# A change to a kernel

A Trainium2 kernel in Tile for eight cores. Each change is traced through the code before it is run; then its result is given, and at the end why.

## The inputs

From the reference program:

~~~python
D_MODEL = 2048
BATCH = 1
SEQ = 256
DEPTH = 2
PLE_DIM = 256
D_FF = 4 * D_MODEL
EPS = 1e-6
SB_HEADS = 8
SB_HEAD_DIM = D_MODEL // (2 * SB_HEADS)
SB_BLOCK = 128
SB_W = SB_HEADS * SB_HEAD_DIM
GLA_HEADS = 8
GLA_DV = D_MODEL // (2 * GLA_HEADS)
GLA_DK = GLA_DV // 2
GLA_GATE_RANK = 16
GLA_TAU = 16.0
GLA_CHUNK = 64
GLA_K = GLA_HEADS * GLA_DK
GLA_V = GLA_HEADS * GLA_DV
AB_SPLITS = [SB_W, 2 * SB_W, 3 * SB_W, 3 * SB_W + GLA_K, 3 * SB_W + 2 * GLA_K,
             3 * SB_W + 2 * GLA_K + GLA_V, 3 * SB_W + 2 * GLA_K + GLA_V + GLA_GATE_RANK]
AB_IN = 3 * SB_W + 2 * GLA_K + 2 * GLA_V + GLA_GATE_RANK
AB_OUT = SB_W + GLA_V
SSD_INNER = 2 * D_MODEL
SSD_HEAD_DIM = 64
SSD_HEADS = SSD_INNER // SSD_HEAD_DIM
SSD_GROUPS = 8
SSD_STATE = 128
SSD_CONV = 4
SSD_CHUNK = 128
SSD_BC = SSD_GROUPS * SSD_STATE
SSD_CONV_DIM = SSD_INNER + 2 * SSD_BC
SSD_IN = SSD_INNER + SSD_CONV_DIM + SSD_HEADS
kernel_name = "hybrid_stickbreak_gla_ssd_block"
F32 = jnp.float32
~~~

The reference program's inputs, by name, type and shape, before any split over the cores:

~~~text
x: bfloat16 [1, 256, 2048]
p: bfloat16 [2, 1, 256, 256]
norm_mix: bfloat16 [2, 2048]
norm_mlp: bfloat16 [2, 2048]
ab_w_in: bfloat16 [1, 2048, 6160]
ab_w_gate_up: bfloat16 [1, 16, 512]
ab_b_gate: bfloat16 [1, 512]
ab_gla_norm: bfloat16 [1, 128]
ab_w_out: bfloat16 [1, 2048, 2048]
ssd_w_in: bfloat16 [1, 2048, 10304]
ssd_conv_w: bfloat16 [1, 4, 6144]
ssd_conv_b: bfloat16 [1, 6144]
ssd_dt_bias: bfloat16 [1, 64]
ssd_a_log: bfloat16 [1, 64]
ssd_d: bfloat16 [1, 64]
ssd_norm: bfloat16 [1, 4096]
ssd_w_out: bfloat16 [1, 4096, 2048]
mlp_w_up: bfloat16 [2, 2048, 8192]
mlp_w_down: bfloat16 [2, 8192, 2048]
ple_w_proj: bfloat16 [2, 256, 2048]
ple_w_gate: bfloat16 [2, 2048, 2048]
final_norm: bfloat16 [2048]
~~~

## The kernel

This version passes the check below. Parts that the changes do not touch are left out, as marked.

~~~python
from contextlib import ExitStack
import concourse.bass as bass
from concourse import mybir
BF = mybir.dt.bfloat16
F32 = mybir.dt.float32
AF = mybir.ActivationFunctionType
OP = mybir.AluOpType
AX = mybir.AxisListType
C8 = ("core_a", "core_b", "hbm")
GROUPS = [list(range(8))]
D = 2048
EPS = 1e-6
def input_shard_spec():
    return {
        "norm_mlp": (None, C8),
        "ab_w_gate_up": (None, None, C8),
        "ab_b_gate": (None, C8),
        "ab_w_out": (None, None, C8),
        "ssd_dt_bias": (None, C8),
# ... lines 20 to 28 stand in the diff
    }
def kernel(tc, ins, outs):
    nc = tc.nc
    V, S, P, T = nc.vector, nc.scalar, nc.gpsimd, nc.tensor
    out = outs[0]
    es = ExitStack()
    with es:
        cp = es.enter_context(tc.tile_pool(name="const", bufs=1))
        wp = es.enter_context(tc.tile_pool(name="wts", bufs=1))
        ap = es.enter_context(tc.tile_pool(name="act", bufs=2))
        ph1 = ExitStack()
        a1 = ph1.enter_context(tc.tile_pool(name="ph1", bufs=2))
        pp = es.enter_context(tc.tile_pool(name="psum", bufs=8, space=bass.MemoryType.PSUM))
        def psum(shape, dt=F32):
            return pp.tile(shape, dt, name="ps", tag="ps")
        def bc(ap_, shape):
            return ap_.to_broadcast(shape)
        def rcv_tile(w=256):
            big_ = ap.tile([128, 8 * 258], BF, name="rcv", tag="rcv", bufs=4)
            return big_[:, 0:8 * w].rearrange("p (r f) -> p r f", r=8)
# ... lines 49 to 51 left out
        def wdma(out_ap, in_ap, depth=4):
            i = nc.sync.dma_start(out=out_ap, in_=in_ap)
            if gate_on[0] is not None:
                tc.add_manual_dep(i.ins, gate_on[0].ins.name,
                                  mybir.DependencyInfo(mybir.DependencyClass.Sync, mybir.DependencyReason.DATA),
                                  reason="weights behind the exchanges")
                gate_on[0] = None
            if len(chain) >= depth:
                tc.add_manual_dep(i.ins, chain[-depth].ins.name,
                                  mybir.DependencyInfo(mybir.DependencyClass.Sync, mybir.DependencyReason.DATA),
                                  reason="pace weight loads")
            chain.append(i)
            return i
        gate_on = [None]
        def rowsrc(a):
            return a.rearrange("(k p) c -> p k c", p=128)
        def sdma(out_ap, in_ap):
            nc.sync.dma_start(out=out_ap, in_=in_ap)
        def load_blk(shape, tag, src, kstep, cstep, bufs=None, name=None, depth=4, depth2=None):
            w = wp.tile(shape, BF, name=name or tag, tag=tag, bufs=bufs)
            for c in range(0, shape[2], cstep):
                for k in range(0, shape[1], kstep):
                    wdma(w[:, k:k + kstep, c:c + cstep], src[:, k:k + kstep, c:c + cstep],
                         depth2 if depth2 and 2 * c >= shape[2] else depth)
            return w
        def xload(t):
# ... lines 78 to 84 stand in the diff
        sdma(g0r[16:17, :], ins["ab_gla_norm"][:, :])
        xs.append(xload(1))
        pid = nc.sync.partition_id()
        win = wp.tile([128, 16, 784], BF, name="win", tag="W1")
        wsrc = ins["ab_w_in"][0].rearrange("(k p) c -> p k c", p=128)
        GQ, GK, GV, GL, SQ, SK, GO, SV = 0, 64, 128, 256, 272, 400, 528, 656
        wdma(win[:, :, GL:GL + 16], wsrc[:, :, 5120:5136], 3)
        wdma(win[:, :, GK:GK + 64], wsrc[:, :, bass.ds(pid * 64 + 3584, 64)], 3)
        wdma(win[:, :, GV:GV + 128], wsrc[:, :, bass.ds(pid * 128 + 4096, 128)], 3)
        wgu = cp.tile([32, 64], BF, name="wgu")
        sdma(wgu[0:16, :], ins["ab_w_gate_up"][0])
        sdma(wgu[16:17, :], ins["ab_b_gate"][:, :])
        wdma(win[:, :, GQ:GQ + 64], wsrc[:, :, bass.ds(pid * 64 + 3072, 64)], 3)
        wdma(win[:, :, SQ:SQ + 128], wsrc[:, :, bass.ds(pid * 128, 128)], 3)
        xo = []
        for t in range(2):
            xo_t = a1.tile([128, 256], BF, name="xo_t")
            sdma(xo_t[:], ins["x"][0, t * 128:(t + 1) * 128, bass.ds(pid * 256, 256)])
            xo.append(xo_t)
        wdma(win[:, :, SK:SK + 128], wsrc[:, :, bass.ds(pid * 128 + 1024, 128)], 3)
        prm = cp.tile([64, 128], BF, name="prm")
        V.memset(prm[:], 0.0)
        sdma(prm[16:20, :], ins["norm_mlp"].rearrange("l (j p) -> (l j) p", p=128))
        sdma(prm[20:22, :], ins["norm_mix"][1, bass.ds(pid * 256, 256)].rearrange("(j p) -> j p", p=128))
        wdma(win[:, :, GO:GO + 128], wsrc[:, :, bass.ds(pid * 128 + 5136, 128)], 3)
        sdma(prm[23:27, :], ins["ssd_norm"][0].rearrange("(j p) -> j p", p=128))
        cw = ins["ssd_conv_w"][0]
        for k in range(2):
            sdma(prm[27 + k * 6:31 + k * 6, :], cw[k, bass.ds(pid * 512, 512)].rearrange("(j p) -> j p", p=128))
        wdma(win[:, :, SV:SV + 128], wsrc[:, :, bass.ds(pid * 128 + 2048, 128)], 3)
        for k in range(2, 4):
# ... lines 116 to 122 stand in the diff
        cbv = ins["ssd_conv_b"][0]
        sdma(prm[51:55, :], cbv[bass.ds(pid * 512, 512)].rearrange("(j p) -> j p", p=128))
        sdma(prm[55:56, :], cbv[bass.ds(pid * 128 + 4096, 128)].rearrange("(j p) -> j p", p=128))
# ... lines 126 to 132 stand in the diff
        sdma(wproj[:], ins["ple_w_proj"].rearrange("l (k p) c -> p l k c", p=128))
        up = [None, None]
        dn = [None, None]
        wg = [None, None]
        up[0] = load_blk([128, 16, 1024], "up", rowsrc(ins["mlp_w_up"][0]), 4, 256, depth2=2)
        rows_b = cp.tile([128, 24], BF, name="rows_b")
        sdma(rows_b[:, 0:8], ins["ssd_dt_bias"][0].partition_broadcast(128))
        sdma(rows_b[:, 8:16], ins["ssd_a_log"][0].partition_broadcast(128))
# ... lines 141 to 148 stand in the diff
        identf = cp.tile([128, 128], F32, name="identf")
        P.memset(identf[:], 0.0)
        aff(identf[:], [[-1, 128]], OP.not_equal, 1.0, 0, 1)
        identb = cp.tile([128, 128], BF, name="identb")
        V.tensor_copy(identb[:], identf[:])
        onesf = cp.tile([128, 128], F32, name="onesf")
        V.memset(onesf[:], 1.0)
        onesb = cp.tile([128, 128], BF, name="onesb")
        V.memset(onesb[:], 1.0)
        neghalf = cp.tile([128, 1], F32, name="neghalf")
        V.memset(neghalf[:], -0.5)
        ge_rc = cp.tile([128, 128], F32, name="ge_rc")
        P.memset(ge_rc[:], 1.0)
        aff(ge_rc[:], [[-1, 128]], OP.is_ge, 0.0, 0, 1)
        le_rc = cp.tile([128, 128], F32, name="le_rc")
        P.memset(le_rc[:], 1.0)
# ... lines 165 to 169 left out
        V.memset(sgn[0:64, :], 1.0)
        V.memset(sgn[64:128, :], -1.0)
        qsc = cp.tile([128, 1], F32, name="qsc")
        V.memset(qsc[0:64, :], 0.125)
        V.memset(qsc[64:128, :], 1.0)
        ga = a1.tile([32, 256], BF, name="ga", bufs=1)
        V.memset(ga[:], 1.0)
        ke = a1.tile([128, 3, 64], BF, name="ke", bufs=1)
        V.memset(ke[:], 0.0)
        g0T = cp.tile([128, 32], F32, name="g0T")
        pps = psum([128, 32], BF)
        T.transpose(pps[:, 0:17], g0r[0:17, :], identb[0:17, 0:17])
        V.tensor_copy(g0T[:, 0:17], pps[:, 0:17])
        xT = a1.tile([128, 16, 256], BF, name="xT", bufs=1)
        h = [None, None]
        r0, sss = [], []
# ... lines 186 to 192 stand in the diff
                ps = psum([128, 4, 128], BF)
                for k in range(4):
                    kk = q * 4 + k
                    T.transpose(ps[:, k, :], xs[t][:, kk * 128:(kk + 1) * 128], identb[:])
                if q != 3:
                    V.tensor_tensor(out=xT[:, q * 4:(q + 1) * 4, t * 128:(t + 1) * 128], in0=ps[:],
                                    in1=bc(g0T[:, q * 4:(q + 1) * 4].unsqueeze(2), [128, 4, 128]), op=OP.mult)
                else:
                    for k in range(4):
                        S.activation(xT[:, 12 + k, t * 128:(t + 1) * 128], ps[:, k, :], AF.Copy, scale=g0T[:, 12 + k:13 + k])
        for t in range(2):
            ss = sss[t]
            V.tensor_scalar(out=ss[:], in0=ss[:], scalar1=1.0 / D, scalar2=EPS, op0=OP.mult, op1=OP.add)
            r_ = ap.tile([128, 1], F32, name="r0")
            P.tensor_tensor(out=r_[:], in0=ss[:], in1=neghalf[:], op=OP.pow)
            r0.append(r_)
        big = cp.tile([128, 128], BF, name="big")
        V.tensor_scalar(out=big[:], in0=ge_rc[:], scalar1=1e30, scalar2=None, op0=OP.mult)
        nbig = cp.tile([128, 128], BF, name="nbig")
        V.tensor_scalar(out=nbig[:], in0=ge_rc[:], scalar1=-1e30, scalar2=None, op0=OP.mult)
        lebd = cp.tile([128, 128], F32, name="lebd")
        V.tensor_copy(lebd[:], le_rc[:])
        V.memset(lebd[0:64, 64:128], 0.0)
        gtbd = cp.tile([128, 128], F32, name="gtbd")
        V.tensor_copy(gtbd[:], gt_rc[:])
        V.memset(gtbd[64:128, 0:64], 0.0)
        cumT = cp.tile([128, 128], F32, name="cumT")
        V.tensor_scalar(out=cumT[:], in0=lebd[:], scalar1=-1.0 / 16, scalar2=None, op0=OP.mult)
        sfxT = cp.tile([128, 128], F32, name="sfxT")
        V.tensor_scalar(out=sfxT[:], in0=gtbd[:], scalar1=-1.0 / 16, scalar2=None, op0=OP.mult)
        le8 = cp.tile([128, 128], F32, name="le8")
        V.tensor_scalar(out=le8[:], in0=le_rc[:], scalar1=0.125, scalar2=None, op0=OP.mult)
        turn = {}
        def lane(key, n):
# ... lines 227 to 237 stand in the diff
            dst = ap.tile([128, 8, 1], F32, name="statg", bufs=4)
            with tc.collective(replica_groups=GROUPS, shared_outs=[dst[:]], sems=1, stream=lane(f"s{t}", 2)) as cc:
                inc = cc.remote_dma_broadcast_einops(dst[:], src[:], remote_sem=cc.sems[0], repeat="R p f -> S p R f")
                cc.wait_inc(cc.sems[0], inc, acquire=[dst[:]])
            return dst
        h1_mark = [None]
        def tok_stat(src):
            sq = ap.tile([128, 2, 128], BF, name="sqh", bufs=1)
            h1_mark[0] = S.activation(sq[:], src[:], AF.Square)
            ps = psum([128, 1])
            for j in range(2):
                T.matmul(ps[:], lhsT=sq[:, j, :], rhs=onesb[:, 0:1], start=(j == 0), stop=(j == 1))
            st = ap.tile([128, 1], F32, name="st", bufs=4)
            V.tensor_copy(st[:], ps[:])
            return st
        def rstd_tok(statg, n, power):
            s = ap.tile([128, 1], F32, name="rs_s", bufs=4)
            V.tensor_reduce(out=s[:], in_=statg[:, :, 0], axis=AX.X, op=OP.add)
            V.tensor_scalar(out=s[:], in0=s[:], scalar1=1.0 / n, scalar2=EPS, op0=OP.mult, op1=OP.add)
# ... lines 257 to 262 left out
        def spread(r):
            return spread_mm(spread_dg(r))
# ... lines 265 to 268 left out
        def spread_mm(dg):
            ps = psum([128, 128])
            T.matmul(ps[:], lhsT=onesf[:], rhs=dg[:], start=True, stop=True)
            rb = ap.tile([128, 128], F32, name="rb", bufs=3)
            S.copy(rb[:], ps[:])
            return rb
# ... lines 275 to 288 left out
        for t in range(2):
# ... lines 290 to 294 left out
            vg.append(v_)
            pst_.append(ps)
        psx = psum([128, 2, 128], BF)
        for t in range(2):
            T.transpose(psx[0:16, t, :], gl_s[:, t, :], identb[:])
# ... lines 300 to 310 left out
        V.tensor_scalar(out=mm[:], in0=psg[:], scalar1=-40.0, scalar2=None, op0=OP.max)
# ... lines 312 to 317 left out
        S.copy(rb0[:], psr[:].rearrange("p t f -> p (t f)"))
# ... lines 319 to 328 left out
        V.scalar_tensor_tensor(out=sqT[:], in0=psSQ[:], scalar=sc, in1=rb0[:], op0=OP.mult, op1=OP.mult)
        V.tensor_scalar(out=nsqT[:], in0=sqT[:], scalar1=-1.0, scalar2=None, op0=OP.mult)
# ... lines 331 to 335 left out
        V.scalar_tensor_tensor(out=egr[:], in0=egq[:], scalar=qsc[:], in1=rb0[:], op0=OP.mult, op1=OP.mult)
# ... lines 337 to 339 left out
        V.tensor_tensor(out=qd[:], in0=psq[0:64, :], in1=egr[0:64, :], op=OP.mult)
        ki = a1.tile([64, 256], BF, name="g_ki", bufs=1)
        V.tensor_tensor(out=ki[:], in0=psq[64:128, :], in1=egr[64:128, :], op=OP.mult)
# ... lines 343 to 346 left out
        V.tensor_tensor(out=skT[:], in0=psSK[:], in1=rb0[:], op=OP.mult)
        QK = [(0, 0), (1, 0), (1, 1)]
        zp = psum([128, 3, 128])
        for i, (q, b) in enumerate(QK):
            T.matmul(zp[:, i, :], lhsT=skT[:, tks[b]], rhs=sqT[:, tks[q]], start=True, stop=(b != q))
            if b == q:
                T.matmul(zp[:, i, :], lhsT=identb[:], rhs=nbig[:], start=False, stop=True)
        sp = a1.tile([128, 3, 128], F32, name="s_sp", bufs=1)
        V.tensor_scalar(out=sp[:], in0=zp[:], scalar1=40.0, scalar2=None, op0=OP.min)
# ... lines 356 to 364 left out
        V.tensor_tensor(out=scT[:], in0=scp[:], in1=bc(lebd[:].unsqueeze(1), V2), op=OP.mult)
        st_b = a1.tile([64, 3, 128], BF, name="g_stb", bufs=1)
        V.tensor_tensor(out=sp[:], in0=zp[:], in1=sp[:], op=OP.max)
        state = None
        for c in range(3):
# ... lines 370 to 372 left out
            else:
                V.scalar_tensor_tensor(out=ns[:], in0=state[:], scalar=egq[0:64, c * 64 + 63:c * 64 + 64],
                                       in1=dst_[0:64, c, :], op0=OP.mult, op1=OP.add)
            S.copy(st_b[:, c, :], ns[:])
# ... lines 377 to 386 left out
        S.activation(sq[:], og[:], AF.Square)
        cps = psum([128, 3, 128])
        for i, (q, b) in enumerate(QK):
            T.matmul(cps[:, i, :], lhsT=skT[:, tks[b]], rhs=nsqT[:, tks[q]], start=True, stop=False)
            if b == q:
                T.matmul(cps[:, i, :], lhsT=identb[:], rhs=big[:], start=False, stop=False)
# ... lines 393 to 398 left out
        V.tensor_scalar(out=rr[:], in0=rrp[:], scalar1=1.0 / 128, scalar2=EPS, op0=OP.mult, op1=OP.add)
# ... lines 400 to 402 left out
        V.tensor_tensor(out=ogn[:], in0=og[:], in1=rr[:], op=OP.mult)
# ... lines 404 to 406 left out
        V.tensor_tensor(out=gg[:], in0=psGO[:], in1=rb0[:], op=OP.mult)
        m1 = a1.tile([128, 256], F32, name="go_m", bufs=1)
        V.tensor_scalar(out=m1[:], in0=gg[:], scalar1=-40.0, scalar2=None, op0=OP.max)
# ... lines 410 to 414 left out
        for t in range(2):
# ... lines 416 to 419 left out
            sv.append(v_)
        V.scalar_tensor_tensor(out=m1[:], in0=gg[:], scalar=g0T[:, 16:17], in1=m1[:], op0=OP.mult, op1=OP.mult)
        pays = []
        for t in range(2):
            pay = ap.tile([128, 258], BF, name="pay", tag="pay", bufs=4)[:, 0:256]
            V.tensor_tensor(out=pay[:, 128:256], in0=ogn[:, tks[t]], in1=m1[:, tks[t]], op=OP.mult)
            pays.append(pay)
        ops = psum([128, 2, 128])
        for t in range(2):
            bl = [i for i, (q, b) in enumerate(QK) if q == t]
            for i in bl:
                T.matmul(ops[:, t, :], lhsT=sv[QK[i][1]][:], rhs=w_[:, i, :], start=(i == bl[0]), stop=(i == bl[-1]))
        for t in range(2):
            V.tensor_copy(pays[t][:, 0:128], ops[:, t, :])
            og_ = rcv_tile()
            gather(t, og_, pays[t])
            hg.append(og_)
# ... lines 437 to 439 left out
        T.transpose(pps[:], prm[:], identb[0:64, 0:64])
        V.tensor_copy(prmT[:], pps[:])
        for t in range(2):
            ps = psum([128, 2, 128], BF)
            for j in range(2):
                T.transpose(ps[:, j, :], xo[t][:, j * 128:(j + 1) * 128], identb[:])
            h[t] = ap.tile([128, 2, 128], F32, name="h", tag="h", bufs=4)
            S.copy(h[t][:], ps[:])
# ... lines 448 to 451 left out
        for l in range(2):
            ps = psum([128, 2, 256], BF)
            for t in range(2):
                for k in range(2):
                    T.transpose(ps[:, k, tks[t]], ptok[:, l, t, k * 128:(k + 1) * 128], identb[:])
            pT = a1.tile([128, 2, 256], BF, name="pT")
            S.copy(pT[:], ps[:])
            pTs.append(pT)
# ... lines 460 to 475 left out
        def send(t, pay):
            rc = rcv_tile()
            gather(t, rc, pay)
            rcv[t] = rc
        def new_pay():
            return ap.tile([128, 258], BF, name="pay", tag="pay", bufs=4)[:, 0:256]
        def jf(x):
            return x.rearrange("p (j f) -> p j f", j=2)
        def send_stat(t):
            stg[t] = gather_stat(t, tok_stat(h[t]))
        rcv = [None, None]
        stg = [None, None]
        for t in range(2):
            ps = psum([128, 2, 128])
            for m in range(2):
                for k in range(16):
                    T.matmul(ps[:, m, :], lhsT=wout[:, k, m * 128:(m + 1) * 128],
                             rhs=hg[t][:, k % 8, (k // 8) * 128:(k // 8 + 1) * 128], start=(k == 0), stop=(k == 15))
            pay = new_pay()
            for j in range(2):
                V.scalar_tensor_tensor(out=pay[:, j * 128:(j + 1) * 128], in0=ps[:, j, :], scalar=prmT[:, 16 + j:17 + j],
                                       in1=hgm[t][:, j, :], op0=OP.mult, op1=OP.add)
            send(t, pay)
            hn = ap.tile([128, 2, 128], F32, name="h", tag="h", bufs=4)
            V.tensor_tensor(out=hn[:], in0=ps[:], in1=h[t][:], op=OP.add)
            h[t] = hn
        for t in range(2):
            send_stat(t)
        ph1.close()
        a2 = es.enter_context(tc.tile_pool(name="ph2", bufs=1, reuse_waits="tile"))
        ssi = wp.tile([128, 16, 776], BF, name="ssi", tag="W1")
        ssrc = ins["ssd_w_in"][0].rearrange("(k p) c -> p k c", p=128)
        XC, BC_, CC, DT = 0, 512, 640, 768
        wdma(ssi[:, :, DT:DT + 8], ssrc[:, :, bass.ds(pid * 8 + 10240, 8)])
        for q in range(8):
            ks = slice(q * 2, q * 2 + 2)
            wdma(ssi[:, ks, XC:XC + 512], ssrc[:, ks, bass.ds(pid * 512 + 4096, 512)])
        for c0, s0 in ((BC_, 8192), (CC, 9216)):
            for k in range(0, 16, 4):
# ... lines 515 to 539 stand in the diff
            a = act[t]
            for b in banks:
                ps = psum([128, 4, 128])
                for m in range(4):
                    mm_ = b * 4 + m
                    if m == 2 and between is not None:
                        between()
                    for k in range(16):
                        T.matmul(ps[:, m, :], lhsT=up[l][:, k, mm_ * 128:(mm_ + 1) * 128],
                                 rhs=rcv[t][:, k // 2, (k % 2) * 128:(k % 2 + 1) * 128], start=(k == 0), stop=(k == 15))
# ... lines 550 to 589 stand in the diff
                hgm[t] = ap.tile([128, 2, 128], F32, name="hgm")
                for j in range(2):
                    V.tensor_scalar(out=hgm[t][:, j, :], in0=hq_[:, j, :], scalar1=prmT[:, 20 + j:21 + j], scalar2=None,
                                    op0=OP.mult)
            else:
                pst = psum([128, 2, 128])
                for j in range(2):
                    T.transpose(pst[:, j, :], hq_[:, j, :], identf[:])
                hqt = ap.tile([128, 256], F32, name="hqt", tag="h", bufs=4)
                V.tensor_tensor(out=hqt[:], in0=pst[:].rearrange("p j f -> p (j f)"), in1=hppt[:, t, :], op=OP.add)
                hq[t] = hqt
        gate_mark = [None]
        def ple_gate(t):
            ps = psum([128, 2, 128])
            for m in range(2):
                for k in range(16):
                    T.matmul(ps[:, m, :], lhsT=wg[0][:, k, m * 128:(m + 1) * 128],
                             rhs=rcv[t][:, k // 2, (k % 2) * 128:(k % 2 + 1) * 128], start=(k == 0), stop=(k == 15))
            th = ap.tile([128, 2, 128], F32, name="th", tag="thrg", bufs=1)
            gate_mark[0] = S.activation(th[:], ps[:], AF.Tanh, scale=0.5)
            pay = new_pay()
            tg = ap.tile([128, 2, 128], F32, name="tg", bufs=1)
            V.tensor_tensor(out=tg[:], in0=th[:], in1=hppg[:, :, tks[t]], op=OP.mult)
            V.tensor_tensor(out=jf(pay[:]), in0=tg[:], in1=hgm[t][:], op=OP.add)
            send(t, pay)
            V.tensor_tensor(out=th[:], in0=th[:], in1=hpp[:, :, tks[t]], op=OP.mult)
            hn = ap.tile([128, 2, 128], F32, name="h", tag="h", bufs=4)
            V.tensor_tensor(out=hn[:], in0=th[:], in1=hq[t][:], op=OP.add)
            h[t] = hn
        mlp_up_r2(0, 0)
        rowf = cp.tile([128, 24], F32, name="rowf")
        V.tensor_copy(rowf[:], rows_b[:])
        a_neg = cp.tile([128, 8], F32, name="a_neg")
        S.activation(a_neg[:], rowf[:, 8:16], AF.Exp)
        V.tensor_scalar(out=a_neg[:], in0=a_neg[:], scalar1=-1.0, scalar2=None, op0=OP.mult)
        dhalf = cp.tile([128, 8], F32, name="dhalf")
        V.tensor_scalar(out=dhalf[:], in0=rowf[:, 16:24], scalar1=0.5, scalar2=None, op0=OP.mult)
        diag = a2.tile([128, 30, 128], BF, name="diag")
# ... lines 628 to 640 stand in the diff
        pss_ = [None]
        def fm(t, c0, ps_ap):
            for k in range(16):
                T.matmul(ps_ap, lhsT=ssi[:, k, c0:c0 + 128],
                         rhs=rcv[t][:, k // 2, (k % 2) * 128:(k % 2 + 1) * 128], start=(k == 0), stop=(k == 15))
        def tm(t, rhs, ps_ap):
            for k in range(16):
                T.matmul(ps_ap, lhsT=rcv[t][:, k // 2, (k % 2) * 128:(k % 2 + 1) * 128],
                         rhs=rhs(k), start=(k == 0), stop=(k == 15))
        in_ps = [None, None]
        lws = [None, None]
        def in_x(t):
            psd = psum([128, 512])
            tm(t, lambda k: ssi[:, k, DT:DT + 8], psd[:, 0:8])
            ps = psum([128, 4, 128])
            for i in range(4):
                fm(t, XC + i * 128, ps[:, i, :])
            r = rstd_tok(stg[t], D, -0.5)
# ... lines 659 to 661 left out
        def in_x2(t):
            psd, ps, dg = in_ps[t]
            r = rst[t]
            rb = spread_mm(dg)
# ... lines 666 to 669 left out
            V.tensor_tensor(out=xc[:, 0:4, 3:131], in0=ps[:], in1=bc(rb[:].unsqueeze(1), [128, 4, 128]), op=OP.mult)
            xcs[t] = xc
            dx = a2.tile([128, 8], F32, name="dx", bufs=2)
            V.scalar_tensor_tensor(out=dx[:], in0=psd[:, 0:8], scalar=r[:], in1=rowf[:, 0:8], op0=OP.mult, op1=OP.add)
# ... lines 674 to 683 left out
        def in_dt2(t):
# ... lines 685 to 687 left out
            V.tensor_scalar(out=w1[:], in0=u[:], scalar1=1.0, scalar2=-1.0, op0=OP.add, op1=OP.add)
            eq = a2.tile([128, 8], F32, name="d_eq", bufs=1)
            V.tensor_scalar(out=eq[:], in0=w1[:], scalar1=0.0, scalar2=None, op0=OP.is_equal)
            V.tensor_tensor(out=w1[:], in0=w1[:], in1=eq[:], op=OP.add)
# ... lines 692 to 696 left out
            V.tensor_tensor(out=lw[:], in0=lw[:], in1=eq[:], op=OP.add)
            dt_ = a2.tile([128, 8], F32, name="d_dt", bufs=2)
            V.scalar_tensor_tensor(out=dt_[:], in0=dx[:], scalar=0.0, in1=lw[:], op0=OP.max, op1=OP.add)
# ... lines 700 to 703 left out
        def in_bc(t, between=None):
# ... lines 705 to 710 left out
            V.tensor_tensor(out=xc[:, 4:6, 3:131], in0=ps[:], in1=bc(rb[:].unsqueeze(1), [128, 2, 128]), op=OP.mult)
# ... lines 712 to 714 left out
        def in_z(t):
            psz = psum([128, 512])
            tm(t, lambda k: wz[k // 8][:, k % 8, :], psz[:])
            pszs[t] = psz
        def in_z_ev(t):
# ... lines 720 to 725 left out
            V.scalar_tensor_tensor(out=zs[:], in0=zt[:], scalar=1.0, in1=psz[:], op0=OP.add, op1=OP.mult)
            zss[t] = zs
            rhs_[t] = rh
        def conv(t):
            xc = xcs[t]
            xs2 = a2.tile([128, 6, 128], BF, name="xs2", bufs=2)
            for i0, n in ((4, 2), (0, 4)):
                ps = psum([128, 4, 128])
                for i in range(n):
                    for k in range(4):
                        T.matmul(ps[:, i, :], lhsT=diag[:, k * 6 + i0 + i, :], rhs=xc[:, i0 + i, k:k + 128],
                                 start=(k == 0), stop=False)
                    T.matmul(ps[:, i, :], lhsT=diag[:, 24 + i0 + i, :], rhs=onesb[:], start=False, stop=True)
                tn = a2.tile([128, 4, 128], F32, name="c_tn", tag="f2k", bufs=2)
                S.activation(tn[:, 0:n, :], ps[:, 0:n, :], AF.Tanh, scale=0.5)
                V.scalar_tensor_tensor(out=xs2[:, i0:i0 + n, :], in0=tn[:, 0:n, :], scalar=1.0, in1=ps[:, 0:n, :],
                                       op0=OP.add, op1=OP.mult)
            xs2s[t] = xs2
        ees, cbs = [None, None], [None, None]
        dms = [None, None]
        def seg_dm(t):
            da = das[t]
            dms[t] = []
            for b in range(2):
                dm = a2.tile([128, 4, 128], F32, name="dm", tag="f2k", bufs=2)
                V.tensor_tensor(out=dm[:], in0=bc(gt_rc[:].unsqueeze(1), [128, 4, 128]),
                                in1=bc(da[:, b * 4:b * 4 + 4].unsqueeze(2), [128, 4, 128]), op=OP.mult)
                dms[t].append(dm)
# ... lines 754 to 763 left out
        def ssd_cb(t):
# ... lines 765 to 769 left out
            for i in range(4):
                T.transpose(pst[:, i, :], xs2[:, i, :], identb[:])
            xtk = a2.tile([128, 8, 64], BF, name="xtk", bufs=1)
            S.copy(xtk[:].rearrange("p h e -> p (h e)"), pst[:].rearrange("p i f -> p (i f)"))
# ... lines 774 to 776 left out
        def ssd_cb_ev(t):
# ... lines 778 to 782 left out
            V.tensor_tensor(out=ee[:], in0=ee[:], in1=bc(cbm[:].unsqueeze(1), [128, 8, 128]), op=OP.mult)
            xdt = a2.tile([128, 8, 64], BF, name="xdt", bufs=1)
            V.tensor_tensor(out=xdt[:], in0=xtk[:], in1=bc(dts[t][:].unsqueeze(2), [128, 8, 64]), op=OP.mult)
            yd = a2.tile([128, 8, 64], BF, name="yd", bufs=1)
            V.tensor_tensor(out=yd[:], in0=xtk[:], in1=bc(dhalf[:].unsqueeze(2), [128, 8, 64]), op=OP.mult)
            yos = []
            if t == 1:
# ... lines 790 to 792 left out
                V.tensor_tensor(out=yo[:], in0=pso[:], in1=bc(dec[:].unsqueeze(2), [128, 8, 64]), op=OP.mult)
                ydo = a2.tile([128, 8, 64], BF, name="ydo", tag="xtk", bufs=1)
                V.tensor_tensor(out=ydo[:], in0=yd[:], in1=yo[:], op=OP.add)
                yd = ydo
            else:
                xdd = a2.tile([128, 8, 64], BF, name="xdd", tag="xdd", bufs=1)
                V.tensor_tensor(out=xdd[:], in0=xdt[:], in1=bc(dec[:].unsqueeze(2), [128, 8, 64]), op=OP.mult)
                pss_[0] = xdd
            cbs[t] = (xdt, yd)
        def ssd_ym(t):
            xdt, yd = cbs[t]
            ee = ees[t]
            psy = psum([128, 8, 64])
            for hh in range(8):
                T.matmul(psy[:, hh, :], lhsT=ee[:, hh, :], rhs=xdt[:, hh, :], start=True, stop=False)
                T.matmul(psy[:, hh, :], lhsT=identb[:], rhs=yd[:, hh, :], start=False, stop=True)
            y2 = a2.tile([128, 512], BF, name="y2", bufs=1)
            V.scalar_tensor_tensor(out=y2[:], in0=psy[:].rearrange("p h e -> p (h e)"), scalar=rhs_[t][:], in1=zss[t][:],
                                   op0=OP.mult, op1=OP.mult)
            y2s[t] = y2
        def ssd_yf(t):
            y2 = y2s[t]
            psT = psum([128, 4, 128], BF)
            for i in range(4):
                T.transpose(psT[:, i, :], y2[:, i * 128:(i + 1) * 128], identb[:])
# ... lines 818 to 823 stand in the diff
            stg[t] = gather_stat(t, sy)
        def ssd_state():
            psb = psum([128, 128], BF)
            T.transpose(psb[:], xs2s[0][:, 4, :], identb[:])
            btk = a2.tile([128, 128], BF, name="btk", bufs=1)
            S.copy(btk[:], psb[:])
            pss = psum([128, 512])
            T.matmul(pss[:], lhsT=btk[:], rhs=pss_[0][:].rearrange("p h e -> p (h e)"), start=True, stop=True)
            prev = a2.tile([128, 512], BF, name="prev", tag="xdd", bufs=1)
# ... lines 833 to 855 stand in the diff
        def ssd_pre2(t):
            rb = spread_mm(pdg[t])
            rb_m[t] = rb
            rg = ap.tile([128, 2, 128], F32, name="rg", tag="thrg", bufs=1)
            hgm[t] = ap.tile([128, 2, 128], F32, name="hgm")
            for j in range(2):
                g = prmT[:, 18 + j:19 + j]
                V.tensor_scalar(out=rg[:, j, :], in0=rb[:], scalar1=g, scalar2=None, op0=OP.mult)
                V.tensor_scalar(out=hgm[t][:, j, :], in0=h[t][:, j, :], scalar1=g, scalar2=None, op0=OP.mult)
# ... lines 865 to 873 stand in the diff
            V.tensor_tensor(out=jf(pay[:]), in0=tg[:], in1=hgm[t][:], op=OP.add)
            send(t, pay)
            hn = ap.tile([128, 2, 128], F32, name="h", tag="h", bufs=4)
            V.tensor_tensor(out=hn[:], in0=ps[:], in1=bc(rb[:].unsqueeze(1), [128, 2, 128]), op=OP.mult)
# ... lines 878 to 888 stand in the diff
        in_dt2(0)
        conv(0)
        seg_dm(0)
        in_z(0)
        seg_mm(0)
        in_z_ev(0)
        ssd_cb(0)
        send_stat(1)
        ssd_cb_ev(0)
        in_x(1)
        ssd_ym(0)
# ... lines 900 to 913 stand in the diff
        ssd_cb_ev(1)
        in_z_ev(1)
# ... lines 916 to 937 stand in the diff
                T.matmul(ps[:], lhsT=rcv[t][:, k // 2, (k % 2) * 128:(k % 2 + 1) * 128], rhs=wg[1][:, k, :],
                         start=(k == 0), stop=(k == 15))
            th = ap.tile([128, 256], F32, name="th", tag="thrg", bufs=1)
            S.activation(th[:], ps[:], AF.Tanh, scale=0.5)
            V.tensor_tensor(out=th[:], in0=th[:], in1=hppt[:, t, :], op=OP.mult)
            hn = ap.tile([128, 256], F32, name="hn", tag="h", bufs=4)
            V.tensor_tensor(out=hn[:], in0=th[:], in1=hq[t][:], op=OP.add)
            pay = ap.tile([128, 129], F32, name="payf", tag="pay", bufs=4)
            jy = ap.tile([128, 258], BF, name="pay", tag="pay", bufs=4)[:, 0:256]
            S.activation(jy[:], hn[:], AF.Square, accum_out=pay[:, 128:129])
            V.tensor_tensor(out=pay[:, 0:128].bitcast(BF), in0=hn[:], in1=gfin[:], op=OP.mult)
            rc = ap.tile([128, 8, 129], F32, name="rcf", tag="rcv", bufs=4)
            gather(t, rc, pay)
            return rc
        def finish(t, rc):
            s = ap.tile([128, 1], F32, name="rs_s", bufs=4)
            V.tensor_reduce(out=s[:], in_=rc[:, :, 128], axis=AX.X, op=OP.add)
# ... lines 955 to 967 stand in the diff
~~~

## The check

Each version is built for the chip and then run in the instruction-level simulator with its race detector on. The run must end, and the outputs must be finite and agree with the reference within bounds. A version can fail by a data race, a semaphore race, a deadlock, NaN or inf, wrong values, a read of memory that it has not written, or a refusal by the build. The simulator fills memory that was never written with NaN and refuses most reads of bytes that still belong to an earlier tile. Tile gives a tile its slot at its first write; tiles of one tag take their slots in the order in which the code first writes them, while other ready work may be reordered; a deadlock over slots is found when the kernel is built.

## Change 1, to the kernel above

~~~diff
--- before.py
+++ after.py
@@ -20,9 +20,9 @@
         "ssd_a_log": (None, C8),
         "ssd_d": (None, C8),
         "ssd_norm": (None, C8),
-        "ssd_w_out": (None, C8, None),
+        "ssd_w_out": (None, None, C8),
         "mlp_w_up": (None, None, C8),
-        "mlp_w_down": (None, C8, None),
+        "mlp_w_down": (None, None, C8),
         "ple_w_proj": (None, None, C8),
         "ple_w_gate": (None, None, C8),
         "final_norm": (C8,),
@@ -78,7 +78,18 @@
             x_t = ap.tile([128, 8 * 258], BF, name="rcv", tag="rcv", bufs=4)[:, 0:D]
             sdma(x_t[:], ins["x"][0, t * 128:(t + 1) * 128, :])
             return x_t
-        junks = [ap.tile([128, D], BF, name="junk", tag="payr", bufs=2) for _ in range(2)]
+        def buf8(name):
+            return ap.tile([128, 2 * D], BF, name=name, tag="payr", bufs=1)
+        junk = buf8("junk")
+        junks = [junk[:, 0:D], junk[:, D:2 * D]]
+        def load_dn(l, depth):
+            w = wp.tile([128, 64, 256], BF, name="dn", tag="dn")
+            src = rowsrc(ins["mlp_w_down"][l])
+            for b in range(2):
+                for r in range(8):
+                    k = r * 8 + b * 4
+                    wdma(w[:, k:k + 4, :], src[:, k:k + 4, :], depth)
+            dn[l] = w
         xs = [xload(0)]
         g0r = cp.tile([32, 128], BF, name="g0r")
         sdma(g0r[0:16, :], ins["norm_mix"][0].rearrange("(k p) -> k p", p=128))
@@ -116,7 +127,7 @@
             sdma(prm[27 + k * 6:31 + k * 6, :], cw[k, bass.ds(pid * 512, 512)].rearrange("(j p) -> j p", p=128))
         for i in range(2):
             sdma(prm[31 + i:31 + i + 19:6, :], cw[:, bass.ds(pid * 128 + 4096 + 1024 * i, 128)])
-        wout = wp.tile([128, 16, 256], BF, name="wout", tag="w8", bufs=4)
+        wout = wp.tile([128, 16, 256], BF, name="wout", tag="w8a")
         wos = rowsrc(ins["ab_w_out"][0])
         for k in range(0, 8, 4):
             wdma(wout[:, k:k + 4, :], wos[:, k:k + 4, :])
@@ -126,7 +137,7 @@
         sdma(prm[56:57, :], cbv[bass.ds(pid * 128 + 5120, 128)].rearrange("(j p) -> j p", p=128))
         for k in range(8, 16, 4):
             wdma(wout[:, k:k + 4, :], wos[:, k:k + 4, :])
-        ptw = ap.tile([128, D], BF, name="ptw", tag="payr", bufs=2)
+        ptw = wp.tile([128, 2 * D], BF, name="ptw", tag="w8c")
         ptok = ptw[:, 0:1024].rearrange("p (l t c) -> p l t c", l=2, t=2)
         sdma(ptok[:], ins["p"][:, 0].rearrange("l (t q) c -> q l t c", q=128))
         wproj = ptw[:, 1024:2048].rearrange("p (l k c) -> p l k c", l=2, k=2)
@@ -141,8 +152,8 @@
         sdma(rows_b[:, 16:24], ins["ssd_d"][0].partition_broadcast(128))
         gfin = cp.tile([128, 256], BF, name="gfin")
         sdma(gfin[:], ins["final_norm"][:].partition_broadcast(128))
-        dn[0] = load_blk([128, 8, 2048], "dn", rowsrc(ins["mlp_w_down"][0]), 4, 256)
-        wg[0] = load_blk([128, 16, 256], "w8", rowsrc(ins["ple_w_gate"][0]), 4, 256, bufs=4, name="wg")
+        load_dn(0, 4)
+        wg[0] = load_blk([128, 16, 256], "w8b", rowsrc(ins["ple_w_gate"][0]), 4, 256, name="wg")
         def aff(tile_ap, pattern, cmp, fill, base, cm):
             P.affine_select(out=tile_ap, in_=tile_ap, pattern=pattern, compare_op=cmp, fill=fill, base=base,
                             channel_multiplier=cm)
@@ -186,7 +197,7 @@
         for t in range(2):
             junk = junks[t]
             ss = ap.tile([128, 1], F32, name="ss")
-            S.activation(junk[:], xs[t][:], AF.Square, accum_out=ss[:])
+            S.activation(junk, xs[t][:], AF.Square, accum_out=ss[:])
             sss.append(ss)
         for t in range(2):
             for q in range(4):
@@ -227,11 +238,11 @@
             turn[key] = turn.get(key, -1) + 1
             return f"{key}{turn[key] % n}"
         def gather(t, dst, src):
-            with tc.collective(replica_groups=GROUPS, shared_outs=[dst[:]], sems=1, stream=lane(f"m{t}", 3)) as cc:
+            with tc.collective(replica_groups=GROUPS, shared_outs=[dst[:]], sems=1, stream=lane(f"m{t}", 4)) as cc:
                 inc = cc.remote_dma_broadcast_einops(dst[:], src[:], remote_sem=cc.sems[0], repeat="R p f -> S p R f")
                 cc.wait_inc(cc.sems[0], inc, acquire=[dst[:]])
         def a2a(t, dst, src):
-            with tc.collective(replica_groups=GROUPS, shared_outs=[dst[:]], sems=1, stream=lane(f"m{t}", 3)) as cc:
+            with tc.collective(replica_groups=GROUPS, shared_outs=[dst[:]], sems=1, stream=lane(f"m{t}", 4)) as cc:
                 inc = cc.remote_dma_broadcast_einops(dst[:], src[:], remote_sem=cc.sems[0], rearrange="R p S f -> S p R f")
                 cc.wait_inc(cc.sems[0], inc, acquire=[dst[:]])
         def gather_stat(t, src):
@@ -515,25 +526,34 @@
                 ks = slice(k, k + 4)
                 wdma(ssi[:, ks, c0:c0 + 128], ssrc[:, ks, bass.ds(pid * 128 + s0, 128)], 2)
         wz = []
-        for q in range(2):
-            wz_ = wp.tile([128, 8, 512], BF, name="wz", tag="w8", bufs=4)
-            for q2 in range(4):
-                wdma(wz_[:, q2 * 2:q2 * 2 + 2, :],
-                     ssrc[:, q * 8 + q2 * 2:q * 8 + q2 * 2 + 2, bass.ds(pid * 512, 512)], 2)
-            wz.append(wz_)
         wso = []
         wos2 = rowsrc(ins["ssd_w_out"][0])
+        def load_wz():
+            for q, tag in enumerate(("w8c", "w8d")):
+                w = wp.tile([128, 8, 512], BF, name="wz", tag=tag)
+                for k in range(0, 8, 2):
+                    wdma(w[:, k:k + 2, :], ssrc[:, q * 8 + k:q * 8 + k + 2, bass.ds(pid * 512, 512)], 2)
+                wz.append(w)
         def load_wso():
-            for q in range(2):
-                w = wp.tile([128, 2, 2048], BF, name="wso", tag="w8", bufs=4)
-                for k in range(2):
-                    for c in range(0, D, 1024):
-                        wdma(w[:, k, c:c + 1024], wos2[:, 2 * q + k, c:c + 1024], 3)
+            for q, tag in enumerate(("w8a", "w8b")):
+                w = wp.tile([128, 16, 256], BF, name="wso", tag=tag)
+                for k in range(0, 16, 4):
+                    wdma(w[:, k:k + 4, :], wos2[:, 16 * q + k:16 * q + k + 4, :], 3)
                 wso.append(w)
         act = [None, None]
         r2 = [None, None]
         hq = [None, None]
-        payr = [None, None]
+        segs = [[None, None], [None, None]]
+        dps = [None, None]
+        gx = [None]
+        def seg_buf(l, t, b):
+            if (l, t, b) in ((0, 1, 1), (1, 1, 0)):
+                w = buf8("seg")
+            elif l == 1 and t == 0:
+                return gx[0][:, 1 + b]
+            else:
+                w = wp.tile([128, 2 * D], BF, name="seg", tag={(0, 0, 0): "w8c", (0, 0, 1): "w8d", (0, 1, 0): "w8a", (1, 1, 1): "w8d"}[l, t, b])
+            return w[:].rearrange("p (r f) -> p r f", r=8)
         def mlp_up(l, t, banks=(0, 1), between=None):
             if banks[0] == 0:
                 act[t] = ap.tile([128, 8, 128], BF, name="act")
@@ -550,40 +570,35 @@
                 rl = ap.tile([128, 4, 128], BF, name="relu")
                 S.activation(rl[:], ps[:], AF.Relu)
                 V.tensor_tensor(out=a[:, b * 4:b * 4 + 4, :], in0=rl[:], in1=rl[:], op=OP.mult)
+                seg = seg_buf(l, t, b)
+                gather(t, seg, a[:, b * 4:b * 4 + 4, :].rearrange("p m f -> p (m f)"))
+                segs[t][b] = seg
         def mlp_up_r2(l, t):
             mlp_up(l, t, (0,))
             dg = spread_dg(rstd_tok(stg[t], D, -1))
             mlp_up(l, t, (1,))
             r2[t] = spread_mm(dg)
-        def mlp_down(l, t, banks):
-            if banks[0] == 0:
-                payr[t] = ap.tile([128, 8, 256], BF, name="payr", tag="payr", bufs=2)
-            pay = payr[t]
-            for b in banks:
-                ps = psum([128, 4, 128])
-                for m in range(4):
-                    mm_ = b * 4 + m
-                    for k in range(8):
-                        T.matmul(ps[:, m, :], lhsT=dn[l][:, k, mm_ * 128:(mm_ + 1) * 128], rhs=act[t][:, k, :],
-                                 start=(k == 0), stop=(k == 7))
-                V.tensor_tensor(out=pay[:, 2 * b:2 * b + 2, :].rearrange("p s (j f) -> p (s j) f", j=2), in0=ps[:],
-                                in1=bc(r2[t][:].unsqueeze(1), [128, 4, 128]), op=OP.mult)
-            if banks[-1] == 3:
-                rc = rcv_tile()
-                a2a(t, rc, pay)
-                rcv[t] = rc
+        def mlp_down(l, t, ms=(0, 1)):
+            if ms[0] == 0:
+                dps[t] = psum([128, 2, 128])
+            ps = dps[t]
+            for m in ms:
+                for b in range(2):
+                    for r in range(8):
+                        for q in range(4):
+                            T.matmul(ps[:, m, :], lhsT=dn[l][:, r * 8 + b * 4 + q, m * 128:(m + 1) * 128],
+                                     rhs=segs[t][b][:, r, q * 128:(q + 1) * 128], start=(b == 0 and r == 0 and q == 0),
+                                     stop=(b == 1 and r == 7 and q == 3))
         def mlp_sum(l, t):
-            ps = psum([128, 256])
-            for r in range(8):
-                T.matmul(ps[:], lhsT=identb[:], rhs=rcv[t][:, r, :], start=(r == 0), stop=(r == 7))
-            pay = ap.tile([128, 258], BF, name="pay", tag="pay", bufs=4)[:, 0:256]
-            hv = h[t][:].rearrange("p j f -> p (j f)")
-            V.tensor_tensor(out=pay[:], in0=ps[:], in1=hv, op=OP.add)
+            pay = new_pay()
+            ds = ap.tile([128, 2, 128], F32, name="tg", bufs=1)
+            V.tensor_tensor(out=ds[:], in0=dps[t][:], in1=bc(r2[t][:].unsqueeze(1), [128, 2, 128]), op=OP.mult)
+            V.tensor_tensor(out=jf(pay), in0=ds[:], in1=h[t][:], op=OP.add)
             rc = rcv_tile()
             gather(t, rc, pay)
             rcv[t] = rc
             hq_ = ap.tile([128, 2, 128], F32, name="hq")
-            V.tensor_tensor(out=hq_[:].rearrange("p j f -> p (j f)"), in0=ps[:], in1=hv, op=OP.add)
+            V.tensor_tensor(out=hq_[:], in0=ds[:], in1=h[t][:], op=OP.add)
             if l == 0:
                 V.tensor_tensor(out=hq_[:], in0=hq_[:], in1=hpp[:, :, tks[t]], op=OP.add)
                 hq[t] = hq_
@@ -628,13 +643,14 @@
         for i in range(30):
             V.tensor_scalar(out=diag[:, i, :], in0=identb[:], scalar1=prmT[:, 27 + i:28 + i], scalar2=None, op0=OP.mult)
         mlp_up_r2(0, 1)
-        mlp_down(0, 0, (0, 1, 2, 3))
-        mlp_down(0, 1, (0, 1))
+        mlp_down(0, 0)
         mlp_sum(0, 0)
-        mlp_down(0, 1, (2, 3))
+        load_wz()
+        mlp_down(0, 1)
+        mlp_sum(0, 1)
         ple_gate(0)
-        mlp_sum(0, 1)
         send_stat(0)
+        ple_gate(1)
         xcs, dts, das, zss, rhs_ = [None] * 2, [None] * 2, [None] * 2, [None] * 2, [None] * 2
         rst, rbs, xs2s, y2s, yTs = [None] * 2, [None] * 2, [None] * 2, [None] * 2, [None] * 2
         rb_m = [None, None]
@@ -818,6 +834,9 @@
             yT = a2.tile([128, 4, 128], BF, name="yT", tag="xtk", bufs=1)
             V.tensor_tensor(out=yT[:], in0=psT[:], in1=bc(prmT[:, 23:27].unsqueeze(2), [128, 4, 128]), op=OP.mult)
             yTs[t] = yT
+            yb = buf8("yg")[:].rearrange("p (r f) -> p r f", r=8) if t == 0 else gx[0][:, 0]
+            gather(t, yb, yT[:].rearrange("p i f -> p (i f)"))
+            yg[t] = yb
             sy = ap.tile([128, 1], F32, name="st", bufs=4)
             jy = psum([128, 512])
             S.activation(jy[:], y2[:], AF.Square, accum_out=sy[:])
@@ -833,23 +852,13 @@
             S.activation(prev[:], pss[:], AF.Copy, scale=0.125)
             pss_[0] = prev
         def ssd_out(t):
-            yT = yTs[t]
-            pay = ap.tile([128, 8, 256], BF, name="payr", tag="payr", bufs=2)
-            for b in range(4):
-                ps = psum([128, 4, 128])
-                for m in range(4):
-                    mm_ = b * 4 + m
-                    for k in range(4):
-                        T.matmul(ps[:, m, :], lhsT=wso[k // 2][:, k % 2, mm_ * 128:(mm_ + 1) * 128], rhs=yT[:, k, :],
-                                 start=(k == 0), stop=(k == 3))
-                dst = pay[:, 2 * b:2 * b + 2, :].rearrange("p s (j f) -> p (s j) f", j=2)
-                if b % 2 == 0:
-                    S.copy(dst, ps[:])
-                else:
-                    V.tensor_copy(dst, ps[:])
-            rc = rcv_tile()
-            a2a(t, rc, pay)
-            rcv[t] = rc
+            ps = psum([128, 2, 128])
+            for m in range(2):
+                for k in range(32):
+                    T.matmul(ps[:, m, :], lhsT=wso[k // 16][:, k % 16, m * 128:(m + 1) * 128],
+                             rhs=yg[t][:, k // 4, (k % 4) * 128:(k % 4 + 1) * 128], start=(k == 0), stop=(k == 31))
+            dps[t] = ps
+        yg = [None, None]
         rgs, pdg = [None, None], [None, None]
         def ssd_pre(t):
             pdg[t] = spread_dg(rstd_tok(stg[t], 4096, -0.5))
@@ -865,9 +874,7 @@
             rgs[t] = rg
         def ssd_sum(t):
             rb = rb_m[t]
-            ps = psum([128, 2, 128])
-            for r in range(8):
-                T.matmul(ps[:].rearrange("p j f -> p (j f)"), lhsT=identb[:], rhs=rcv[t][:, r, :], start=(r == 0), stop=(r == 7))
+            ps = dps[t]
             pay = new_pay()
             tg = ap.tile([128, 2, 128], F32, name="tg", bufs=1)
             V.tensor_tensor(out=tg[:], in0=ps[:], in1=rgs[t][:], op=OP.mult)
@@ -878,11 +885,10 @@
             V.tensor_tensor(out=hn[:], in0=hn[:], in1=h[t][:], op=OP.add)
             h[t] = hn
         in_x(0)
-        ple_gate(1)
         gate_on[0] = gate_mark[0]
         load_wso()
         up[1] = load_blk([128, 16, 1024], "up", rowsrc(ins["mlp_w_up"][1]), 4, 256, depth=3)
-        dn[1] = load_blk([128, 8, 2048], "dn", rowsrc(ins["mlp_w_down"][1]), 4, 256, depth=3)
+        load_dn(1, 3)
         in_x2(0)
         in_dt(0)
         in_bc(0)
@@ -900,14 +906,15 @@
         in_x2(1)
         in_dt(1)
         in_bc(1, between=lambda: ssd_yf(0))
+        gx[0] = wp.tile([128, 3, 8, 512], BF, name="gx", tag="W1")
         in_dt2(1)
         ssd_state()
-        ssd_out(0)
+        conv(1)
         ssd_pre(0)
-        conv(1)
         ssd_pre2(0)
         seg_dm(1)
         seg_mm(1)
+        ssd_out(0)
         ssd_sum(0)
         ssd_cb(1)
         in_z(1)
@@ -916,22 +923,22 @@
         mlp_up(1, 0, (0,), between=lambda: ssd_ym(1))
         ssd_yf(1)
         send_stat(0)
-        ssd_out(1)
-        ssd_pre(1)
         dg0 = spread_dg(rstd_tok(stg[0], D, -1))
         mlp_up(1, 0, (1,))
+        ssd_pre(1)
+        r2[0] = spread_mm(dg0)
         ssd_pre2(1)
-        r2[0] = spread_mm(dg0)
+        ssd_out(1)
         ssd_sum(1)
-        mlp_down(1, 0, (0, 1))
+        mlp_down(1, 0, (0,))
         send_stat(1)
         gate_on[0] = h1_mark[0]
-        wg[1] = load_blk([128, 16, 256], "w8", rowsrc(ins["ple_w_gate"][1]), 4, 256, bufs=4, name="wg", depth=2)
+        wg[1] = load_blk([128, 16, 256], "w8c", rowsrc(ins["ple_w_gate"][1]), 4, 256, name="wg", depth=2)
         mlp_up_r2(1, 1)
-        mlp_down(1, 0, (2, 3))
-        mlp_down(1, 1, (0, 1))
+        mlp_down(1, 0, (1,))
         mlp_sum(1, 0)
-        mlp_down(1, 1, (2, 3))
+        mlp_down(1, 1)
+        mlp_sum(1, 1)
         def ple_last(t):
             ps = psum([128, 256])
             for k in range(16):
@@ -955,13 +962,13 @@
             V.tensor_scalar(out=s[:], in0=s[:], scalar1=1.0 / D, scalar2=EPS, op0=OP.mult, op1=OP.add)
             r = ap.tile([128, 1], F32, name="rs_r", bufs=4)
             P.tensor_tensor(out=r[:], in0=s[:], in1=neghalf[:], op=OP.pow)
-            o = ap.tile([128, 8, 256], BF, name="o", tag="payr", bufs=2)
+            o = ob[:, t * D:(t + 1) * D].rearrange("p (r f) -> p r f", r=8)
             for q in range(2):
                 V.tensor_scalar(out=o[:, q * 4:q * 4 + 4, :], in0=rc[:, q * 4:q * 4 + 4, 0:128].bitcast(BF), scalar1=r[:], scalar2=None,
                                 op0=OP.mult)
                 nc.sync.dma_start(out=out[0, t * 128:(t + 1) * 128, q * 1024:(q + 1) * 1024],
                                   in_=o[:, q * 4:q * 4 + 4, :].rearrange("p r f -> p (r f)"))
+        ob = buf8("o")
         f0 = ple_last(0)
-        mlp_sum(1, 1)
         finish(0, f0)
         finish(1, ple_last(1))
~~~

### Trace

1. Hunks in diff order.
 - Specs: `ssd_w_out` and `mlp_w_down` become column shards, [4096, 256] and [8192, 256] per core.
 - `buf8`: tag payr, one slot of 8192 B; `junk` is one tile in two halves; `load_dn` fills `dn` [128, 64, 256].
 - `wout` to w8a, `ptw` to wp tag w8c, `wg[0]` to w8b; `load_dn(0, 4)`.
 - `S.activation(junk, ...)`.
 - `lane(f"m{t}", 4)` in both helpers.
 - `load_wz` (w8c, w8d), `load_wso` (w8a, w8b), `seg_buf` over w8a, w8c, w8d, payr and `gx`.
 - `mlp_up` gathers each activation bank; `mlp_down` sums 64 row blocks into `dps[t]`; `mlp_sum` scales by `r2`.
 - Layer 0 order; `ssd_yf` gathers `yT`; `ssd_out` sums 32 blocks; `ssd_sum` reads `dps`.
 - `ple_gate(1)` earlier; `load_dn(1, 3)`; `gx` in W1; SSD and layer 1 reordered.
 - `o` becomes halves of `ob`.

2. Space. payr was 2 × 4096 B and is 1 × 8192 B. The w8 tag was 4 × 8192 B and is four tags of 8192 B. `dn` was 8·2048·2 = 32768 B and is 64·256·2 = 32768 B. `gx` takes 3·8·512·2 = 24576 B in W1, whose `win` takes 16·784·2 = 25088 B. The total is unchanged.

3. Does the down projection pair the right rows? Core r owns up columns r·1024 onward, and `a` block b·4+q holds ff rows r·1024 + (b·4+q)·128 + p. `load_dn` keeps natural row blocks, with starts k = r·8 + b·4: first 0, middle (b=0, r=4) 32, last (b=1, r=7) 60. All 64 blocks are written. The matmul takes `dn[l][:, r * 8 + b * 4 + q, ...]` against `segs[t][b][:, r, q * 128:...]`; the last is block 63 with slice 384:512. Source [128, 512] against destination [128, 8, 512] fits "R p f -> S p R f". The pairs agree.

4. PSUM in `mlp_down`: [128, 2, 128] fp32 is 1 KiB, one bank. For m=0, start is at b=r=q=0 and stop at b=1, r=7, q=3; then m=1 starts. Could that second start destroy m=0? The Trainium skill's PSUM page says `first_mm` clears bits, not data, over the bank, and m=0 has ended by then, even in the split calls for `(1, 0)`. The m=0 sums survive.

5. Scaling. `r2[t]` has tokens along the free axis, the same on each partition, and `dps[t]` is features by tokens, so the broadcast over m is right. `mlp_up` still squares unnormalised relu and r2 uses power −1, the squared rstd. `ds` has one PSUM input; the name "tg" has the same shape and bufs=1 as in `ple_gate`, and its readers follow at once. `new_pay` and `jf` are defined before the first call.

6. `ssd_out`. `yT` block i on core r holds inner rows r·512 + i·128 + p, block 4r+i. `wso[k // 16][:, k % 16]` was loaded from block 16q+k; k=0, 17, 31 select (0,0), (1,1), (1,15), and `yg` slices (0,0), (4,1), (7,3). These agree. `yg = [None, None]` runs before the first `ssd_yf(0)` call, which is inside `in_bc(1)`. `rgs[t]` is set in `ssd_pre2` before each `ssd_sum`.

7. payr order: junk, seg(0,1,1), yg(0), seg(1,1,0), ob. Reads end in the Square activations, `mlp_down(0, 1)`, `ssd_out(0)` and `mlp_down(1, 1)`, each before the next tile's first write in code order. `ob = buf8("o")` stands before `ple_last(0)` but is first written in `finish(0, f0)`. No cycle forms.

8. The w8 tags. w8a: wout, seg(0,1,0), wso[0]; `mlp_down(0, 1)` precedes `load_wso`. w8b: wg[0], wso[1]; both `ple_gate` calls now precede. w8c: ptw, seg(0,0,0), wz[0], wg[1]; `mlp_down(0, 0)` precedes `load_wz()`, and `in_z(1)` precedes wg[1]. The last readers of `wproj` lie in lines left out, before `send`. w8d: seg(0,0,1), wz[1], seg(1,1,1); `in_z(1)` also closes that.

9. Can the sync queue block on itself? `load_wz` waits for matmuls of `mlp_down(0, 0)`, which need `up[0]`, `dn[0]` and the gathers, all queued earlier. `load_wso` is gated by the tanh of `ple_gate(1)`, whose inputs are `mlp_sum(0, 1)` and wg[0]. up[1] and dn[1] wait for readers already traced. No weight load waits for a load queued behind it.

10. `gx` in W1. ssi has its last printed reads, B and C, in `in_bc(1)`; DT and XC are read in `in_x(1)`. The `gx` tile() call follows. First writes are the gather of seg(1,0,0) into `gx[0][:, 1]`, then `ssd_yf(1)` into `[:, 0]`, then seg(1,0,1) into `[:, 2]`. Could a peer write slice 0 while ssi is still read here, since the collectives use lanes m0 and m1? Each passes `shared_outs=[dst[:]]`, a view of the tracked tile, so its readiness belongs to that tile, whose slot is granted only after ssi's release. The three slices are disjoint, and each reader follows its own `acquire`. How readiness is signalled the Trainium skill does not say; no printed line separates a slice from its tile.

11. Gather sources. `act` has two slots; l=1 t=0 takes a slot after its gathers have read it. Bank 1 of `act` is written while bank 0 may still be sent: disjoint columns 4:8 against 0:4. `yT` shares tag xtk; the next xtk tile is in `ssd_cb(1)`, after the gather in code, so its release includes the send.

12. Reorder and small tags. rb has 3 slots: r2[0], rb_m[1], r2[1] are the largest late live set, three; rb_m[0] ends at `ssd_sum(0)`. dg order is now dg0 then pdg[1], used in that same order. Two were live before as well. thrg with one slot: rg(0) is read in `ssd_sum(0)` before rg(1) is written. Tag h: hqt0, hqt1, hn0, hn1 are four slots, and the slots hn0 and hn1 need, those of ssd t=0 and t=1, end at `mlp_sum(1, 0)` and `mlp_sum(1, 1)`. f2k: conv(1) finishes its tn before `seg_dm(1)`.

13. rcv, four slots. `ssd_out` no longer overwrites `rcv[t]`; `ssd_sum(0)` replaces `rcv[0]` after `in_z(0)`, and `ssd_sum(1)` replaces `rcv[1]` after `in_z(1)`. `mlp_up(1, 0)` then reads the new h payload. `stg[1]` for `ssd_pre(1)` comes from `ssd_yf(1)`, before `send_stat(1)` replaces it. Both are the intended values.

14. PSUM pressure: `dps` in `ssd_out` is consumed immediately; in `mlp_down(1, 0, (0,))` it is held over `send_stat(1)` and `mlp_up_r2(1, 1)`, which need one or two banks at a time. Eight slots suffice for the printed lines there.

15. Weighing. Indices, slot order, space and accumulation close. What remains is builder behaviour: four lanes per token half, and one tile written by several collectives. The riskiest new access is the remote write into `gx` over ssi; the tile call after `in_bc(1, between=lambda: ssd_yf(0))` together with `shared_outs=[dst[:]]` closes it. The forecast is that the version passes.

Verdict before the run: it passes the check (chance of passing: 77 in 100).

### Result

The version passed the check.

## Why change 1 passed

A near version deadlocked:

~~~text
concourse.bass_interp.DeadlockException: Deadlock detected!
Tile rcv_691 (needed by I-693, InstRemoteDMABroadcastHostgenTriggerAnt from kernel.py::241) is waiting for a slot of tag 'rcv' (without tag= or offset=, a tile's tag is its name) of pool 'act' (bufs=4); all of that tag's slots are held by rcv_113, rcv_118, rcv_591, rcv_598.
Tile junk_112 (needed by I-243, InstActivation from kernel.py::200) is waiting for a slot of tag 'payr' of pool 'act' (bufs=1); all of that tag's slots are held by ptw_157.
Tile ssi_773 (needed by I-774, InstDMACopy from kernel.py::53) is waiting for a slot of tag 'W1' of pool 'wts' (bufs=1); all of that tag's slots are held by win_122.
[cut]
~~~

From that version to this one:

~~~diff
--- before.py
+++ after.py
@@ -138,5 +138,5 @@
         for k in range(8, 16, 4):
             wdma(wout[:, k:k + 4, :], wos[:, k:k + 4, :])
-        ptw = buf8("ptw")
+        ptw = wp.tile([128, 2 * D], BF, name="ptw", tag="w8c")
         ptok = ptw[:, 0:1024].rearrange("p (l t c) -> p l t c", l=2, t=2)
         sdma(ptok[:], ins["p"][:, 0].rearrange("l (t q) c -> q l t c", q=128))
@@ -579,10 +579,10 @@
             mlp_up(l, t, (1,))
             r2[t] = spread_mm(dg)
-        def mlp_down(l, t, banks=(0, 1)):
-            if banks[0] == 0:
+        def mlp_down(l, t, ms=(0, 1)):
+            if ms[0] == 0:
                 dps[t] = psum([128, 2, 128])
             ps = dps[t]
-            for b in banks:
-                for m in range(2):
+            for m in ms:
+                for b in range(2):
                     for r in range(8):
                         for q in range(4):
~~~

The tightest place is the single `payr` slot that `buf8` makes (`bufs=1`). Tiles of one tag are first written in code order, and Tile grants a slot at that first write. `ptw` is first written by `sdma(ptok[:], ...)`, before `S.activation(junk, ...)`.

The near version had `ptw = buf8("ptw")`, so `ptw` took the only slot. The message says so: `junk_112`, needed by I-243, waits on `payr`, held by `ptw_157`. `ptw` is freed only after the `ptok` transposes and the `wproj` reads. These are coded behind work that needs `ss`, which that activation produces. Likely the code-order slots of other tags, such as `ps`, keep those readers behind it. The same message shows `rcv` held by `rcv_113` and `rcv_118` (likely `xs`, unreleased because the activation reads them), and `ssi_773` waiting for `win_122`.

Here `tag="w8c"` makes `ptw` the first holder of another slot, and `junk` the first of `payr`. The kernel before the change had `bufs=2`, room for `ptw` beside a junk tile.

The near loop, with `b` outside `m`, was a second fault (not run): the start for m=1 clears the bank's bits, by the PSUM page, so the b=1 matmuls overwrite m=0's b=0 sum. `for m in ms:` outermost avoids it.

On a chip. No chip run of this version is shown, and a pass in the simulator leaves that open.

The trace in hindsight. The forecast was right. Steps 7 and 8 decided it, placing `junk` first in payr and `ptw` first in w8c, though neither says that `ptw` in payr would block; step 4 closed the bank clear.

Step 12, "r2[0], rb_m[1], r2[1] are the largest late live set, three": false. `rb_m[1]` is last read in `ssd_sum(1)`, before `mlp_up_r2(1, 1)` writes `r2[1]`; two are live.

Step 15, "the tile call after" `in_bc` "closes it": false. The slot goes at the first write, the gather in `mlp_up(1, 0, (0,))`, also after `in_bc(1)`.

Step 10's "last printed reads, B and C" rests on left-out `in_bc` lines, and step 8's `wproj` readers are left out too. The pass settles both doubts for the simulator only.

To carry over. When a tag shrinks to one slot, list its tiles by first write, early DMA loads included, and check that each is released without needing a tile later in that list. When two accumulations share a PSUM bank, check that one ends before the other's start.
